# A change to a kernel

A Trainium2 kernel in Tile. Each change is traced through the code before it is run; then its result is given, and at the end why.

## The inputs

From the reference program:

~~~python
D_MODEL = 1024
BATCH = 1
SEQ = 512
DEPTH = 2
CHUNK = 64
N_MIXERS = 2
HEAD_SIZE = 64
N_HEADS = D_MODEL // HEAD_SIZE
D_FF = 4 * D_MODEL
CONV_WIDTH = 3
D_DECAY_LORA = 64
D_AAA_LORA = 64
D_MV_LORA = 32
D_GATE_LORA = 160
N_CONV_LAYERS = (DEPTH + 1) // 2
N_RWKV_LAYERS = DEPTH // 2
N_VRES = max(N_RWKV_LAYERS - 1, 0)
N_MOD = 6
NORM_EPS = 1e-6
GN_EPS = 64e-5
N_A_LAYERS = DEPTH // 2
N_B_LAYERS = DEPTH - N_A_LAYERS
GDN_HEADS = 8
GDN_DK = 128
GDN_DV = 128
GDN_KDIM = GDN_HEADS * GDN_DK
GDN_VDIM = GDN_HEADS * GDN_DV
QKV_DIM = 2 * GDN_KDIM + GDN_VDIM
GDN_PROJ_DIM = QKV_DIM + GDN_VDIM + 2 * GDN_HEADS
CONV_WIDTH_2 = 4
SB_HEADS = 8
SB_DH = D_MODEL // SB_HEADS
SB_DIM = SB_HEADS * SB_DH
Q_BLOCK = 128
D_FF_2 = -(-8 * D_MODEL // (3 * 256)) * 256
EPS = 1e-6
_drawn_inputs = setup_inputs
def setup_inputs(seed=0):
    out = dict(first_inputs(seed))
    for name, value in second_inputs(seed + 1).items():
        if name != "x":
            out[name + "_2"] = value
    return out
def setup_inputs(seed=0):
    import zlib
    import numpy as np
    out = dict(_drawn_inputs(seed))
    spreads = {}
    factors = {'rw_w1': 8.0,
     'rw_w2': 8.0,
     'rw_a0': 7.363,
     'rw_a1': 7.137,
     'rw_a2': 7.176,
     'rw_k_k': 2.97,
     'rw_ln_w': 7.011,
     'rw_ln_b': 8.0,
     'attn_norm_2': 5.245,
     'ffn_norm_2': 5.213,
     'gdn_o_gain_2': 8.0,
     'kv_norm_2': 24.507,
     'k_gain_2': 24.186,
     'sb_q_gain_2': 23.656}
    for name, (base, spread) in spreads.items():
        noise = np.random.default_rng([zlib.crc32(name.encode()), seed]).standard_normal(out[name].shape)
        drawn = base * np.exp(spread * noise) if base else spread * noise
        out[name] = __import__('jax').numpy.asarray(drawn.astype(out[name].dtype))
    for name, factor in factors.items():
        out[name] = (out[name] * factor).astype(out[name].dtype)
    return out
~~~

## The kernel

This version passes the check below. Parts that the changes do not touch are left out, as marked.

~~~python
from contextlib import ExitStack
import numpy as np
import concourse.bass as bass
import concourse.tile as tile
from concourse import mybir
from concourse._compat import with_exitstack
F32 = mybir.dt.float32
F32R = mybir.dt.float32r
AF = mybir.ActivationFunctionType
ALU = mybir.AluOpType
P = 128
S = 512
D = 1024
KD = 8
# ... lines 15 to 88 left out
def layout(I):
    I = {k: np.asarray(v) for k, v in I.items()}
    A = {}
# ... lines 92 to 126 left out
    A["rkv"] = np.concatenate([_blocks(I["rw_w_rkv"][0, i]) for i in range(3)], axis=0)
    A["rwo"] = _blocks(I["rw_w_o"][0])
# ... lines 129 to 131 left out
    l2 = np.zeros((KD, P, 512), np.float32)
    for m in range(KD):
        sl = slice(m * P, (m + 1) * P)
        for q in range(2):
            l2[m, 64 * q:64 * q + 64, :P] = I["rw_w2"][0][:, sl]
            l2[m, 64 * q:64 * q + 64, P:2 * P] = I["rw_a2"][0][:, sl]
        l2[m, :, 2 * P:3 * P] = I["rw_g2"][0][:P, sl]
        for q in range(3):
            l2[m, 32 * q:32 * q + 32, 3 * P:] = I["rw_g2"][0][P:, sl]
    A["l2"] = l2
# ... lines 142 to 151 left out
    A["sout"] = _blocks(I["sb_w_out_2"][0])
    A["fgu"] = np.concatenate(
        [_blocks(_cols(I["ffn_w_gu_2"][i][:, :FF], I["ffn_w_gu_2"][i][:, FF:])) for i in range(2)], axis=0)
    dn = []
    for i in range(2):
        for (a, n) in FCH:
            dn.append(_blocks(I["ffn_w_down_2"][i][a * P:(a + n) * P]).reshape(-1))
    A["fdn"] = np.concatenate(dn)
    return {k: np.ascontiguousarray(v) for k, v in A.items()}
FCH = ((0, 8), (8, 8), (16, 6))
NRAW = 4
# ... lines 163 to 168 stand in the diff
    def __init__(self, ctx, tc, A, out):
        self.ctx, self.tc, self.nc, self.A, self.out = ctx, tc, tc.nc, A, out
        self.const = ctx.enter_context(tc.tile_pool(name="const", bufs=1))
        self.wp = ctx.enter_context(tc.tile_pool(name="wp", bufs=3))
        self.pp = ctx.enter_context(tc.tile_pool(name="pp", bufs=1, space=bass.MemoryType.PSUM))
        nc = self.nc
        self.cst = self.const.tile([P, NCST], F32, name="cst")
        self.vec = self.const.tile([P, NVEC], F32, name="vec")
        nc.sync.dma_start(self.vec, A["vec"])
        self.fill = {}
        for n, w, val in (("onesD", P, 1.0 / D), ("ones1", P, 1.0), ("ones128", P, 1.0 / 128), ("eps6", 1, 1e-6),
# ... lines 180 to 182 left out
        self.x = [self.const.tile([P, S], F32, name=f"x{k}") for k in range(KD)]
# ... lines 184 to 186 left out
        self.sqtag = "t0"
    def C(self, n):
        if n in self.fill:
            return self.fill[n][:, :]
        o, w = CST[n]
        return self.cst[:, o:o + w] if o < NCST else self.cstg[:, o - NCST:o - NCST + w]
    def V(self, n, k=None):
        o = VEC[n]
        return self.vec[:, o:o + KD] if k is None else self.vec[:, o + k:o + k + 1]
    def phase(self, name):
        st = ExitStack()
        self.tmp = st.enter_context(self.tc.tile_pool(name="t" + name, bufs=2))
        return st
    def t(self, pool, tag, shape=(P, S), dt=F32, bufs=None):
        if tag in ("c0", "c1", "c2"):
            bufs = 1
        return pool.tile(list(shape), dt, tag=tag, name=tag, bufs=bufs)
    def ps(self, tag):
        return self.pp.tile([P, S], F32, tag=tag, name=tag, bufs=PSB[tag])
    def psa(self, tag="pA"):
        return self.ps("pA")
    def psm(self):
        return self.ps("mm")
    def wstream(self, src, kt=KD):
        nc = self.nc
        for ap in src:
            raw = self.t(self.wp, "raw", (P, KD, P), F32, NRAW)
            rv = raw[:, :kt, :]
            nc.sync.dma_start(rv, ap.rearrange("p (k c) -> p k c", k=kt))
            yield self.wsplit(rv, kt)
    def wsplit(self, rv, kt=KD, n=P):
        hi = self.t(self.wp, "whi", (P, KD, P), F32R, NSPL)[:, :kt, :n]
        lo = self.t(self.wp, "wlo", (P, KD, P), F32R, NSPL)[:, :kt, :n]
        self.split(rv, hi, lo)
        return hi, lo
    def mm(self, w, ahi, alo, ps=None, kt=KD, start=True, stop=True, msz=P):
        nc = self.nc
        hi, lo = w
        if ps is None:
            ps = self.psm()
        o = ps[:msz, :]
        for k in range(kt):
            for j, (a, b) in enumerate(((hi, ahi), (hi, alo), (lo, ahi))):
                nc.tensor.matmul(o, a[:, k, :], b[k], start=start and k == 0 and j == 0,
                                 stop=stop and k == kt - 1 and j == 2)
        return ps
    def mm2(self, ws, ahi, alo):
        nc = self.nc
        w = [next(ws), next(ws)]
        ps = [self.psm(), self.psm()]
        for k in range(KD):
            for q in range(2):
                hi, lo = w[q]
# ... lines 240 to 242 left out
    def tiles(self, ws, n, ahi, alo):
        for p in self.mm2(ws, ahi, alo):
            yield p
        for _ in range(n - 2):
            yield self.mm(next(ws), ahi, alo)
    def pmul(self, out, a, b, op=ALU.mult):
        self.nc.gpsimd.tensor_tensor(out, a, b, op)
    def split(self, src, hi, lo):
        self.nc.scalar.copy(hi, src)
        self.nc.vector.tensor_tensor(lo, src, hi.bitcast(F32), ALU.subtract)
    def acts(self, pool, tag, n=KD, bufs=None):
        hi = [self.t(pool, f"{tag}h{k}", (P, S), F32R, bufs) for k in range(n)]
        lo = [self.t(pool, f"{tag}l{k}", (P, S), F32R, bufs) for k in range(n)]
        return [h[:, :] for h in hi], [l[:, :] for l in lo]
    def ada_setup(self):
# ... lines 258 to 262 left out
        self.mod = [[self.const.tile([P, KD], F32, name=f"mod{i}{j}") for j in range(6)] for i in range(2)]
    def ada_job(self, i, j, b):
        nc = self.nc
        acc = self.t(self.tmp, "adacc", (P, 256))
        for kk in range(2):
            raw = self.t(self.wp, "raw", (P, KD, P), F32, NRAW).rearrange("p (k q) c -> p k (q c)", q=2)
# ... lines 269 to 276 left out
        ps = self.psa("adaps")
# ... lines 278 to 282 left out
        for _ in range(n):
            if self.pending:
                self.ada_job(*self.pending.pop(0))
    def sumsq(self, k, first):
        nc = self.nc
        if first:
            self.ss = self.t(self.const, "ss")
            nc.scalar.activation(self.ss, self.x[k], AF.Square)
        else:
            sq = self.t(self.tmp, self.sqtag)
            nc.scalar.activation(sq, self.x[k], AF.Square)
            (nc.vector if k == KD - 1 else nc.gpsimd).tensor_tensor(self.ss, self.ss, sq, ALU.add)
    def rstd(self, ps, eps, out=None, scale=-0.5, tag="t1"):
        nc = self.nc
        l = self.t(self.tmp, tag)
        nc.scalar.activation(l, ps, AF.Ln, bias=self.C(eps))
        r = out if out is not None else self.t(self.tmp, "t2" if tag == "t1" else "c2")
        nc.scalar.activation(r, l, AF.Exp, scale=scale)
# ... lines 301 to 304 left out
        nc.scalar.activation(t, r, AF.Square, scale=float(np.sqrt(0.5)))
        nc.vector.scalar_tensor_tensor(t, ps, eps, t, ALU.add, ALU.mult)
        nc.vector.scalar_tensor_tensor(r, t, 1.5, r, ALU.subtract, ALU.mult, reverse0=True)
        return r
    def norm_rstd(self, out=None):
        ps = self.psa("normps")
        self.nc.tensor.matmul(ps, self.C("onesD"), self.ss, start=True, stop=True)
        return self.rstd(ps, "eps6", out)
    def modulated(self, pool, i, j, tag, keep=None):
        nc = self.nc
        r = self.norm_rstd()
        sh, sc = self.mod[i][3 * j], self.mod[i][3 * j + 1]
        G = self.t(self.tmp, "G", (P, KD))
        nc.vector.scalar_tensor_tensor(G, sc, 1.0, self.V(f"norm_g{i}{j}"), ALU.add, ALU.mult)
        hi, lo = (None, None) if keep is not None else self.acts(pool, tag)
# ... lines 320 to 327 left out
    def gained(self, pool, gain, tag):
        nc = self.nc
        hi, lo = self.acts(pool, tag)
# ... lines 331 to 334 left out
    def add_x(self, ps, m, gate=None, last=None):
# ... lines 336 to 342 left out
    def conv_mixer(self):
        nc, A = self.nc, self.A
        with self.phase("cv"), self.tc.tile_pool(name="cv", bufs=1) as pool:
            h = self.modulated(pool, 0, 0, "h")
            yh, yl = self.acts(pool, "y")
            ws = self.tiles(self.wstream([A["cin"][b] for b in range(24)]), 24, *h)
# ... lines 349 to 351 left out
            for pr in range(4):
                cs = []
# ... lines 354 to 377 left out
    def out_proj(self, name, yh, yl, gate=None):
        ws = self.tiles(self.wstream([self.A[name][b] for b in range(8)]), 8, yh, yl)
        for m in range(KD):
            self.add_x(next(ws), m, gate, True)
            self.jobs()
    def out_proj2(self, name, pool, tag, Y, gate=None):
# ... lines 384 to 391 left out
        raw = self.t(self.wp, "raw", (P, KD, P), F32, NRAW)
        self.nc.sync.dma_start(raw, src[:, :, n * P:].rearrange("b p c -> p b c"))
        hi, lo = self.wsplit(raw)
# ... lines 395 to 398 left out
    def mlp(self, i):
        nc, A = self.nc, self.A
        with self.phase("mlp"), self.tc.tile_pool(name="mlp", bufs=1) as pool:
            h = self.modulated(pool, i, 1, "h")
            def up(q):
                hh, hl = self.acts(pool, "g", bufs=2)
                ws = self.tiles(self.wstream([A["mw1"][i * 32 + q * 8 + b] for b in range(8)]), 8, *h)
# ... lines 406 to 415 left out
            def down(q, g):
                ws = self.wstream([A["mw2"][(i * 4 + q) * 8 + b] for b in range(8)])
                for m in range(KD):
                    ps = self.mm(next(ws), *g)
                    self.add_x(ps, m, self.mod[i][5], q == 3)
# ... lines 421 to 428 left out
    def table(self, after=None, name="natural_log_exp_and_others"):
# ... lines 430 to 434 left out
    def inv_scratch(self, dp, n, bufs=2):
        nc = self.nc
        sc = []
        z = self.t(self.wp, "raw", (P, KD, P), F32, NRAW).rearrange("p k c -> p (k c)")[:64, :65]
        nc.gpsimd.memset(z, 0.0)
        for i in range(bufs):
            d1 = dp.tile([n * 65 * 64], F32, name=f"ivd{i}")
            d2 = dp.tile([n * 65 * 64], F32, name=f"ive{i}")
            nc.sync.dma_start(d2[:].rearrange("(n p c) -> p n c", n=n, p=64), z[:, None, :].to_broadcast([64, n, 65]))
            sc.append((d1, d2))
        return sc
    def inv_blocks(self, pool, sc, L, n):
        nc = self.nc
        d1, d2 = sc
        nb = 8 * n
        def diag(d):
            return d[:].rearrange("(u z) -> u z", z=1040)[:, 0:1024].rearrange("u (r k) -> u r k", k=64)[:, :, 0:16]
        def full(d, h):
            v = d[:].rearrange("(c z) -> c z", z=65 * 64)[:, 0:4096].rearrange("c (p k) -> p c k", k=64)
# ... lines 454 to 463 stand in the diff
        for j in range(15):
            k = 15 - j
            self.pmul(T16[:, :k, :j + 1], M[:, j, j + 1:][:, :, None].to_broadcast([nb, k, j + 1]),
                      X16[:, j, :j + 1][:, None, :].to_broadcast([nb, k, j + 1]))
            self.pmul(X16[:, j + 1:, :j + 1], X16[:, j + 1:, :j + 1], T16[:, :k, :j + 1], ALU.add)
            yield None
        nc.sync.dma_start(diag(d2), X16)
        X = self.t(pool, "ivX", (P, n, 64), bufs=2)
        for h in range(2):
            nc.sync.dma_start(X[HALF[h]], full(d2, h))
        yield X
    def inv64(self, pool, L, X, XF):
        nc = self.nc
        tt, mmul = nc.vector.tensor_tensor, nc.tensor.matmul
        n = X.shape[1]
        XT = self.t(pool, "ivXT", (P, n, 64))
        def f2(t):
            return t.rearrange("p n c -> p (n c)")
        def bank():
            return self.ps("pB")[:, 0:64 * n].rearrange("p (n c) -> p n c", n=n)
        nc.vector.transpose(f2(XT), f2(X))
        yield
        for b in (16, 32):
            pt = bank()
            for q in range(n):
                for h in range(2):
                    mmul(pt[HALF[h], q], L[h][:, q], X[HALF[h], q], start=True, stop=True)
            yield
            Tm = self.t(pool, "ivT", (P, n, 64))
            tt(Tm, pt, self.C(f"sv{b}")[:, None, :].to_broadcast([P, n, 64]), ALU.mult)
            yield
            p2 = bank()
            for q in range(n):
                for h in range(2):
                    mmul(p2[HALF[h], q], Tm[HALF[h], q], XT[HALF[h], q], start=True, stop=True)
            yield
            if b == 16:
                tt(XT, XT, p2, ALU.add)
# ... lines 502 to 505 left out
    def inv_dbl(self, pool, L1, LT, LB, n, XF):
        nc = self.nc
        tt = nc.vector.tensor_tensor
# ... lines 509 to 515 left out
        self.pmul(XT, L1, self.C("id64")[:, None, :].to_broadcast([P, n, 64]), ALU.add)
        flip(X, XT)
        b = 2
        while b <= 32:
            pt, p2 = halves(self.ps("pB"))
            msk = self.C(f"lv{b}").rearrange("p (h c) -> p h c", h=2)[:, None, :, :].to_broadcast([P, n, 2, 64])
            T = self.t(pool, "ivT", (P, n, 2, 64))
            for q in range(n):
                nc.tensor.matmul(pt[:, q], LB[:, q], X[:, q], start=True, stop=True)
            tt(T, pt[:, :, None, :].to_broadcast([P, n, 2, 64]), msk, ALU.mult)
            for q in range(n):
                nc.tensor.matmul(p2[:, q], T[:, q].rearrange("p h c -> p (h c)"), XT[:, q], start=True, stop=True)
            if b == 32:
                p1, pe = halves(self.ps("pB"))
                for q in range(n):
                    nc.tensor.matmul(p1[0:64, q], XT[0:64, q], T[0:64, q, 0, :], start=True, stop=True)
                tt(X[0:64], X[0:64], p1[0:64], ALU.add)
            if b < 32:
                tt(XT, XT, p2, ALU.add)
                flip(X, XT)
            else:
                for h in range(2):
                    pr = slice(64 * h, 64 * h + 64)
                    tt(XF[pr, :, pr], XT[pr], p2[pr], ALU.add)
            b *= 2
        for q in range(n):
            nc.tensor.matmul(p1[64:P, q], LT[0:64, q, 64:P], X[0:64, q], start=True, stop=True)
        nc.scalar.copy(X[64:P], p1[64:P])
        for q in range(n):
            nc.tensor.matmul(pe[0:64, q], X[64:P, q], XF[64:P, q, 64:P], start=True, stop=True)
        nc.scalar.copy(XF[0:64, :, 64:P], pe[0:64])
# ... lines 547 to 571 stand in the diff
        rr = self.norm_rstd()
        sh, scl = self.mod[1][0], self.mod[1][1]
        G = self.t(self.tmp, "G", (P, KD))
# ... lines 575 to 597 stand in the diff
                raw = self.t(self.wp, "raw", (P, KD, P), F32, NRAW)[:, :, :n]
                nc.sync.dma_start(raw, A["l1"][:, :, c0:c0 + n])
                w.append(self.wsplit(raw, KD, n))
                c0 += n
            for k in range(KD):
                hi, lo = (self.t(pool, "lx" + x, (P, S), F32R, 2) for x in "hl")
                mixk(j, k, hi, lo)
                for n, (wh, wl), o in zip(ns, w, ps):
                    for q, (a, b) in enumerate(((wh, hi), (wh, lo), (wl, hi))):
                        nc.tensor.matmul(o[:n, :], a[:, k, :], b, start=start and k == 0 and q == 0,
                                         stop=stop and k == KD - 1 and q == 2)
        def small(f, src):
            t = self.t(self.tmp, "t1")
            act(t[0:64, :], src, f)
            o = self.t(keep, f"t{f}", (P, S), F32R)
            nc.scalar.copy(o[0:64, :], t[0:64, :])
            tt(o[64:P, :], t[0:64, :], o[0:64, :].bitcast(F32), ALU.subtract)
            return o
        def kout(m, ps):
            nc.scalar.copy(K[m], ps)
            sq = self.t(self.tmp, "t0")
            act(sq, K[m], AF.Square, scale=self.V("k_k", m))
            pk = self.psa()
# ... lines 621 to 660 stand in the diff
        DEC = float(np.exp(-0.5))
        one65 = self.t(pool, "one65", (P, 8, 65))
        nc.gpsimd.memset(one65, 1.0)
        nc.gpsimd.memset(one65[:, :, 0:1], 0.0)
        omk = self.t(pool, "omk", (P, KD))
        ts(omk, self.V("k_a"), -1.0, 1.0, ALU.mult, ALU.add)
        def T(tag, shape=(P, S), bufs=1, dt=F32):
            return self.t(pool, tag, shape, dt, bufs)
        def v3(t):
# ... lines 670 to 683 stand in the diff
            for nm, T2, c0, o in (("w", Tw, 0, lw[:, :, 1:65]), ("a", Ta, P, a)):
                ps = self.ps("pB")
                mmul(ps, wh[:, c0:c0 + P], T2, start=True, stop=False)
                mmul(ps, wl[0:64, c0:c0 + P], T2[0:64, :], start=False, stop=True)
                e = T("e")
                ts(e, ps, self.V(nm + "0", m), -40.0, ALU.add, ALU.max)
                act(e, e, AF.Exp, scale=-1.0)
                act(e, e, AF.Ln, bias=self.C("one"))
                act(o, v3(e), AF.Exp, scale=-1.0)
            cs = T("cs", (P, 8, 65))
            nc.vector.tensor_tensor_scan(f2(cs), f2(one65), f2(lw), 0.0, ALU.mult, ALU.add)
            cm = T("cm", (P, 8, 65))
            self.pmul(cm, cs, cs[:, :, 32:33].to_broadcast([P, 8, 65]), ALU.subtract)
            ep, em = lw, cs[:, :, 0:64]
            act(ep, cm, AF.Exp, scale=-DEC)
            act(em, cm[:, :, 1:65], AF.Exp, scale=DEC)
            tt(fc[:, 0:7, m], cm[:, 0:7, 64], cm[:, 1:8, 0], ALU.subtract)
            nb = T("nb", (P, 8, 64))
            nc.scalar.copy(nb, nrm[:, m, :][:, :, None].to_broadcast([P, 8, 64]))
            pn = self.psa()
            for c in range(4):
                nc.tensor.transpose(pn[:, c * P:(c + 1) * P], f2(nb[:, 2 * c:2 * c + 2]), self.C("ident"))
            kk = nb
            stt(kk, v3(K[m]), self.V("k_k", m), v3(pn), ALU.mult, ALU.mult)
            k2 = T("k2", (P, 8, 64), 2)
            act(k2, a, AF.Identity, scale=self.V("k_a", m), bias=omk[:, m:m + 1])
            self.pmul(k2, k2, v3(K[m]))
            ar, kb = T("ar", (P, 8, 2, 64), 2), T("kb", (P, 8, 2, 64))
            stt(ar[:, :, 0, :], kk, -1.0, ep[:, :, 0:64], ALU.mult, ALU.mult)
            self.pmul(a, kk, a)
            tt(kb[:, :, 0, :], a, em, ALU.mult)
            self.pmul(kb[:, :, 1, :], k2, em)
            lo, hi = HALF
            nc.sync.dma_start(dr["kb"][hi, :, m], kb[hi])
            for i in range(2):
                nc.sync.dma_start(dr["kb"][lo, :, m, i], kb[lo, :, 1 - i])
            return ep, k2, ar
        def rest(m, ep, k2, ar):
            r = self.mm(next(wr), *mr)
            tt(ar[:, :, 1, :], v3(r), ep[:, :, 1:65], ALU.mult)
            nc.sync.dma_start(dr["ar"][:, :, m], ar)
            bo = T("bo")
# ... lines 726 to 767 stand in the diff
            return x.rearrange("p a t -> p (a t)")
        def heads(ms):
            return [(m, h, HALF[h], HALF[1 - h]) for m in ms for h in range(2)]
        def grp(g):
            return range(4 * g, 4 * g + 4), slice(4 * g, 4 * g + 4)
        def loads(c):
# ... lines 774 to 786 stand in the diff
            O = d["O"] = [T(f"O{h}", (P, KD, 2, 64), NB) for h in range(2)]
            for g in range(2):
                ms, sl = grp(g)
                pg = [self.psa(), self.psa()]
                for m, h, r, _ in heads(ms):
                    mmul(pg[h][:, (m % 4) * P:(m % 4 + 1) * P], f2(KB[r, m]), f2(AR[r, m]), start=True, stop=True)
                yield
                for h in range(2):
                    tt(O[h][:, sl].rearrange("p m a t -> p m (a t)"), pg[h].rearrange("p (m x) -> p m x", m=4),
                       self.C("ms")[:, None, :].to_broadcast([P, 4, P]), ALU.mult)
                yield
        def tokens(c):
            d = t[c]
            NN = d["NN"] = [T(f"NN{h}", bufs=2) for h in range(2)]
            pt = [hc(self.psa()) for _ in range(2)]
            for m, h, r, _ in heads(range(KD)):
                nc.tensor.transpose(pt[h][:, m], f2(d["KB"][r, m]), self.C("ident")[r, r])
            yield
            for h in range(2):
                nc.scalar.copy(NN[h], pt[h])
            yield
        def lts(c):
            O = t[c]["O"]
            return [O[1][HALF[0], :, 0, :], O[0][HALF[1], :, 0, :]]
        def blocks(c):
            for X in self.inv_blocks(pool, sc[c % 2], lts(c), KD):
                yield
            t[c]["X"] = X
        def inverse(c):
            XF = t[c]["XF"] = T("XF", bufs=2)
            yield from self.inv64(pool, lts(c), t[c]["X"], XF)
        def chain(c):
            d = t[c]
            AR, O, UV, NN, XF = d["AR"], d["O"], d["UV"], d["NN"], d["XF"]
            S0 = t["S"] if c else None
            p1, p2 = hc(self.psm()), hc(self.psm())
            rhs = T("rhs")
            Sn = T("S", bufs=2)
            for g in range(2):
                ms, sl = grp(g)
                for m in ms:
                    for _, h, r, w in heads([m]):
                        if c:
                            mmul(p1[w, m], AR[r, m, 0], S0[r, m], start=True, stop=False)
                    for _, h, r, w in heads([m]):
                        mmul(p1[w, m], O[h][r, m, 0], UV[h][r, m], start=c == 0, stop=True)
                yield
                nc.scalar.copy(rhs[:, sl], p1[:, sl])
            yield
            for g in range(2):
                ms, sl = grp(g)
                for m, h, r, w in heads(ms):
                    mmul(p2[w, m], XF[w, m], rhs[w, m], start=True, stop=True)
                yield
                nc.scalar.copy(UV[0][HALF[1], sl], p2[HALF[1], sl])
                nc.vector.tensor_copy(UV[1][HALF[0], sl], p2[HALF[0], sl])
            yield
            p3 = hc(self.psm())
            if c < 7:
                for g in range(2):
                    ms, sl = grp(g)
                    for m, h, r, w in heads(ms):
                        mmul(p3[r, m], NN[h][:, m], UV[h][:, m], start=True, stop=True)
                    yield
                    f = fc[:, c, sl][:, :, None].to_broadcast([P, 4, 64])
                    if c:
                        tt(Sn[:, sl], p3[:, sl], S0[:, sl], ALU.add)
# ... lines 854 to 856 left out
                yield
            py = d["y"] = hc(self.ps("pC"))
            for m in range(KD):
                for _, h, r, w in heads([m]):
                    mmul(py[r, m], UV[h][:, m], O[h][:, m, 1], start=True, stop=c == 0)
                for _, h, r, w in heads([m]):
                    if c:
                        mmul(py[r, m], S0[r, m], AR[r, m, 1], start=False, stop=True)
                if m == 3:
                    yield
            t["S"] = Sn
# ... lines 868 to 878 stand in the diff
            yc = self.t(self.tmp, "c0")
            tt(yc, py, rr, ALU.mult)
            yield
# ... lines 882 to 889 stand in the diff
            gens = list(gens)
            while gens:
                for g in list(gens):
                    if next(g, self) is self:
                        gens.remove(g)
# ... lines 895 to 916 stand in the diff
                                                                   space=bass.MemoryType.DRAM) as dp:
            self.cstg = self.t(pool, "cstg", (P, NCSTG - NCST))
            nc.sync.dma_start(self.cstg, A["cst"][:, NCST:])
            rb = self.t(pool, "rfin")
            self.norm_rstd(rb)
            fa = self.t(pool, "fa", (P, KD))
            nc.vector.tensor_tensor(fa, self.V("final_g"), self.V("attn_norm0"), ALU.mult)
            ah, al = self.gained(pool, lambda k: fa[:, k:k + 1], "a")
            for k in range(KD):
                nc.vector.scalar_tensor_tensor(self.x[k], self.x[k], self.V("final_g", k), rb, ALU.mult, ALU.mult)
                self.sumsq(k, k == 0)
            r12 = self.t(pool, "r12")
            self.norm_rstd(r12)
            nc.vector.tensor_tensor(r12, r12, rb, ALU.mult)
            w = self.t(pool, "gab", (P, KD, 16))
            nc.sync.dma_start(w, A["gab"])
            wh = self.t(pool, "gabh", (P, KD, 16), F32R)
            wl = self.t(pool, "gabl", (P, KD, 16), F32R)
            self.split(w[:, :, :], wh[:, :, :], wl[:, :, :])
            ps = self.mm((wh, wl), ah, al, msz=16)
            ab = self.t(pool, "ab", (16, S))
            nc.vector.tensor_tensor(ab, ps[:16, :], r12[:16, :], ALU.mult)
            pt = self.psa("gt")
            for c in range(4):
                nc.tensor.matmul(pt[:, c * 16:(c + 1) * 16], ab[:, c * P:(c + 1) * P], self.C("ident")[:16, :16],
                                 start=True, stop=True)
            nat = self.t(pool, "gnat", (P, 4, 16))
            nc.scalar.copy(nat, pt[:, :64].rearrange("p (c h) -> p c h", c=4))
# ... lines 945 to 950 left out
            nc.vector.tensor_tensor(z, nat[:, :, 8:16], hd[:, None, 8:16].to_broadcast([P, 4, 8]), ALU.add)
# ... lines 952 to 954 left out
            pt = self.psa("gt")
# ... lines 956 to 974 left out
            O = [self.t(pool, f"o{k}") for k in range(KD)]
            ws = self.wstream([A["gin"][b] for b in range(32)])
# ... lines 977 to 986 left out
    def softplus(self, out, z, pool, tag, shape, zlin=None):
# ... lines 988 to 990 left out
        nc.scalar.activation(e, e, AF.Exp, scale=-1.0)
# ... lines 992 to 998 left out
        nc.scalar.activation(e, e, AF.Exp, scale=-1.0)
        nc.scalar.activation(e, e, AF.Ln, bias=self.C("one")[:n])
        nc.scalar.activation(e, e, AF.Exp, scale=-1.0)
# ... lines 1002 to 1005 left out
    def gdn_head(self, pool, hd, ws, ah, al, r12, pads, rows, XT, beta, ngc, kdc, O):
        nc = self.nc
        tt, stt, ts = nc.vector.tensor_tensor, nc.vector.scalar_tensor_tensor, nc.vector.tensor_scalar
        def T(tag, shape=(P, S), bufs=1):
            return self.t(pool, tag, shape, F32, bufs)
        def v3(a):
            return a.rearrange("p (c t) -> p c t", c=4)
# ... lines 1013 to 1040 left out
        ps = self.mm(next(ws), ah, al)
# ... lines 1042 to 1045 left out
        kb = T("kb")
# ... lines 1047 to 1056 left out
        pk, pv = self.psa("pkt"), self.psa("pvt")
# ... lines 1058 to 1076 left out
        po = self.ps("pO")
# ... lines 1078 to 1080 left out
            pp = self.ps("pC")
# ... lines 1082 to 1107 left out
        pn = self.ps("pC")
# ... lines 1109 to 1112 left out
    def ffn(self, i, last=False):
        nc, A = self.nc, self.A
        with self.phase("ffn"), self.tc.tile_pool(name="ffn", bufs=1) as pool:
            rb = self.t(pool, "rb")
            ah, al = self.gained(pool, lambda k: self.V(f"ffn_norm{i}", k), "a")
            self.norm_rstd(rb)
            ws = self.tiles(self.wstream([A["fgu"][i * 44 + b] for b in range(44)]), 44, ah, al)
            def up(n):
                hh, hl = self.acts(pool, "g", bufs=2)
                for m in range(n):
                    pg, pu = next(ws), next(ws)
# ... lines 1124 to 1153 left out
    def sb(self):
        nc, A, tc = self.nc, self.A, self.tc
        with self.phase("sb"), tc.tile_pool(name="sb", bufs=1) as pool:
            kh, kl = self.gained(pool, lambda k: self.V("kv_norm", k), "kv")
            qh, ql = self.gained(pool, lambda k: self.V("attn_norm1", k), "qa")
            rb = self.t(pool, "rb")
# ... lines 1160 to 1165 left out
            O = [self.t(pool, f"o{k}") for k in range(KD)]
            ws = self.wstream([A["skvq"][b] for b in range(24)])
# ... lines 1168 to 1170 left out
    def sb_head(self, pool, h, ws, ka, qa, rb, qg, O):
        nc = self.nc
        tt, stt = nc.vector.tensor_tensor, nc.vector.scalar_tensor_tensor
        def T(tag, shape=(P, S), bufs=1):
            return self.t(pool, tag, shape, F32, bufs)
# ... lines 1176 to 1187 left out
        ps = self.mm(next(ws), *ka)
# ... lines 1189 to 1191 left out
        pv = self.psa("pv")
# ... lines 1193 to 1197 left out
        po = self.ps("pO")
# ... lines 1199 to 1201 left out
        for i in range(3, -1, -1):
            n = S - i * P
            sl = slice(i * P, S)
            pz = self.ps("pB")
# ... lines 1206 to 1211 left out
            sh, sl_ = (self.t(pool, "sph" + x, (P, S), F32R, 2) for x in "hl")
            self.split(sp[:, :n], sh[:, :n], sl_[:, :n])
            pc = self.ps("pC")
# ... lines 1215 to 1236 left out
    def run(self, phases=None):
        self.start = self.phase("st")
        nc = self.nc
        on = (lambda n: phases is None or n in phases)
        self.ada_setup()
        self.table(self.last_act)
        jord = (1, 0, 2, 3, 4, 5)
        order = [(i, j, b) for i in range(2) for j in jord for b in range(4)]
        self.pending = order
        for k in range(KD):
            self.sumsq(k, k == 0)
        if on("conv") or on("mlp0"):
            self.jobs(8)
            nc.sync.dma_start(self.cst, self.A["cst"][:, 0:NCST])
        else:
            self.pending = self.pending[24:] if on("rwkv") or on("mlp1") else []
            nc.sync.dma_start(self.cst, self.A["cst"][:, 0:NCST])
            self.jobs(24)
        if not on("conv"):
            if on("mlp0"):
                self.jobs(16)
            if on("rwkv"):
                self.jobs(24)
        self.start.close()
        if on("conv"):
            self.conv_mixer()
        if on("mlp0"):
            self.mlp(0)
        if on("rwkv"):
            self.rwkv()
        if on("mlp1"):
            self.mlp(1)
        if on("gdn"):
            self.gdn()
        if on("ffn0"):
            self.ffn(0, last=phases is not None and "ffn1" not in phases and "sb" not in phases)
        if on("sb"):
            self.sb()
        if on("ffn1"):
            self.ffn(1, True)
        elif not (phases is not None and phases[-1] == "ffn0"):
            for k in range(KD):
                self.nc.sync.dma_start(self.out[k], self.x[k])
# ... lines 1280 to 1297 left out
~~~

## The check

Each version is built for the chip and then run in the instruction-level simulator with its race detector on. The run must end, and the outputs must be finite and agree with the reference within bounds. A version can fail by a data race, a semaphore race, a deadlock, NaN or inf, wrong values, a read of memory that it has not written, or a refusal by the build. The simulator fills memory that was never written with NaN and refuses most reads of bytes that still belong to an earlier tile. Tile gives a tile its slot at its first write; tiles of one tag take their slots in the order in which the code first writes them, while other ready work may be reordered; a deadlock over slots is found when the kernel is built.

## Change 1, to the kernel above

~~~diff
--- before.py
+++ after.py
@@ -163,6 +163,8 @@
 NSPL = 2
 PSB = {"mm": 2, "pA": 2, "pB": 2, "pC": 1, "pO": 1}
 HALF = (slice(0, 64), slice(64, P))
+TH = S // 2
+TOK = (slice(0, TH), slice(TH, S))
 class Ctx:
     pass
 class Kern:
@@ -454,10 +456,10 @@
             return v[:, n * h:n * h + n]
         for h in range(2):
             nc.sync.dma_start(full(d1, h), L[h])
-        M = self.t(pool, "ivM", (nb, 16, 16), bufs=2)
+        M = self.t(pool, "ivM", (nb, 16, 16))
         nc.sync.dma_start(M, diag(d1))
         yield None
-        X16 = self.t(pool, "ivX16", (nb, 16, 16), bufs=2)
+        X16 = self.t(pool, "ivX16", (nb, 16, 16))
         T16 = self.t(pool, "ivT16", (nb, 16, 16))
         nc.gpsimd.memset(X16, 0.0)
         nc.gpsimd.memset(X16.rearrange("p i j -> p (i j)")[:, 0:256:17], 1.0)
@@ -547,25 +549,27 @@
     def rwkv(self):
         nc, A, tc = self.nc, self.A, self.tc
         with ExitStack() as outer:
+            def pool(name, st=None, side=None):
+                return (st or outer).enter_context(tc.tile_pool(name=name, bufs=1, side=side, reuse_waits="tile"))
             dp = outer.enter_context(tc.tile_pool(name="rd", bufs=1, space=bass.MemoryType.DRAM))
             dr = {n: dp.tile(sh, F32, name="s" + n) for n, sh in (
-                ("ar", [P, 8, KD, 2, 64]), ("kb", [P, 8, KD, 2, 64]), ("v", [4, P, 2, KD, 64]),
-                ("g1", [P, 8, KD, 64]), ("g2", [P, 8, KD, 64]))}
+                ("ar", [P, 8, KD, 2, 64]), ("kb", [P, 8, KD, 2, 64]))}
+            for n, sh in (("v", [2, P, 2, KD, 64]), ("g1", [P, 4, KD, 64]), ("g2", [P, 4, KD, 64])):
+                dr[n] = [dp.tile(sh, F32, name=f"s{n}{i}") for i in range(2)]
             sc = self.inv_scratch(dp, 16)
-            keep = outer.enter_context(tc.tile_pool(name="rk", bufs=1))
-            fc = self.t(keep, "fc", (P, 8, KD))
-            with tc.tile_pool(name="rm", bufs=1) as mix:
-                with self.phase("ra"), tc.tile_pool(name="ra", bufs=1) as pool:
-                    f = self.rwkv_first(mix, pool)
-                with self.phase("rf"), tc.tile_pool(name="rf", bufs=1) as pool:
+            fc = self.t(pool("rk"), "fc", (P, 8, KD))
+            half = [ExitStack() for _ in range(2)]
+            late = [pool(f"rv{i}", half[i], "right") for i in (1, 0)][::-1]
+            with ExitStack() as st:
+                mix = pool("rm", st)
+                with self.phase("ra"), ExitStack() as s2:
+                    f = self.rwkv_first(mix, pool("ra", s2), late)
+                with self.phase("rf"), ExitStack() as s2:
                     self.table(self.last_act)
-                    self.rwkv_factors(pool, dr, fc, *f)
-            yk = outer.enter_context(tc.tile_pool(name="ry", bufs=1))
-            Y = [self.t(yk, "y" + x, (P, KD, S), F32R) for x in "hl"]
-            with self.phase("rb"), tc.tile_pool(name="rb", bufs=1) as pool:
-                self.wkv(pool, dr, sc, fc, Y)
-                self.out_proj("rwo", *[[y[:, k, :] for k in range(KD)] for y in Y], self.mod[1][2])
-    def rwkv_first(self, keep, pool):
+                    self.rwkv_factors(pool("rf", s2), dr, fc, *f)
+            K, mv, Tg, Tg2 = f[0], f[3], *f[-2:]
+            self.wkv(pool, half, dr, sc, fc, K, mv, Tg, Tg2)
+    def rwkv_first(self, keep, pool, late):
         nc, A = self.nc, self.A
         tt, stt, ts = nc.vector.tensor_tensor, nc.vector.scalar_tensor_tensor, nc.vector.tensor_scalar
         act = nc.scalar.activation
@@ -575,23 +579,30 @@
         stt(G, scl, 1.0, self.V("norm_g10"), ALU.add, ALU.mult)
         h = [self.t(pool, f"hh{k}", (P, S + 1)) for k in range(KD)]
         xx = [self.t(pool, f"xx{k}") for k in range(KD)]
-        mv, mr = self.acts(keep, "mv"), self.acts(keep, "mr")
+        mr = self.acts(keep, "mr")
+        mv = [[[self.t(late[i], f"m{x}{k}", (P, TH), F32R) for k in range(KD)] for x in "hl"] for i in range(2)]
         nrm = self.t(keep, "nrm", (P, KD, 8))
-        K = [self.t(keep, f"k{m}") for m in range(KD)]
+        K = [self.t(late[1], f"k{m}") for m in range(KD)]
         def mixk(j, k, hi, lo):
             t = self.t(self.tmp, "t3")
             stt(t, xx[k], self.V(f"mu{j}", k), h[k][:, 1:], ALU.mult, ALU.add)
-            self.split(t, hi, lo)
-        def mix(j, mx):
-            for k in range(KD):
-                mixk(j, k, mx[0][k], mx[1][k])
+            nc.scalar.copy(hi, t)
+            (nc.gpsimd if k % 2 else nc.vector).tensor_tensor(lo, t, hi.bitcast(F32), ALU.subtract)
+        def mixv(j, k):
+            t = self.t(self.tmp, "t3")
+            stt(t, xx[k], self.V(f"mu{j}", k), h[k][:, 1:], ALU.mult, ALU.add)
+            for i in range(2):
+                nc.scalar.copy(mv[i][0][k], t[:, TOK[i]])
+            for i in range(2):
+                (nc.gpsimd if i else nc.vector).tensor_tensor(mv[i][1][k], t[:, TOK[i]], mv[i][0][k].bitcast(F32),
+                                                              ALU.subtract)
         for k in range(KD):
             nc.gpsimd.memset(h[k][:, 0:1], 0.0)
             xn = self.t(self.tmp, "t0")
             self.pmul(xn, self.x[k], rr)
             act(h[k][:, 1:], xn, AF.Identity, bias=sh[:, k:k + 1], scale=G[:, k:k + 1])
             (tt if k % 2 else nc.gpsimd.tensor_tensor)(xx[k], h[k][:, :S], h[k][:, 1:], ALU.subtract)
-            mixk(2, k, mv[0][k], mv[1][k])
+            mixv(2, k)
         def lora(j, c0, ns, ps, start=True, stop=True):
             w = []
             for n in ns:
@@ -621,40 +632,50 @@
             for c in range(4):
                 nc.tensor.matmul(pk[:, 2 * c:2 * c + 2], sq[:, c * P:(c + 1) * P], self.C("hsel"), start=True, stop=True)
             ts(nrm[:, m, :], pk[:, 0:8], 1e-24, None, ALU.max)
-        ws = self.tiles(self.wstream([A["rkv"][8 + b] for b in range(8)]), 8, *mv)
+        ws = self.wstream([A["rkv"][8 + b] for b in range(8)])
+        def ktile(m):
+            w = next(ws)
+            ps = self.psm()
+            for i in range(2):
+                self.mm(w, *mv[i], ps=ps[:, TOK[i]])
+            kout(m, ps)
         for m in range(2):
-            kout(m, next(ws))
+            ktile(m)
         pw = self.ps("pB")
         lora(1, 0, (P,), (pw,), stop=False)
-        kout(2, next(ws))
+        ktile(2)
         lora(4, P, (P,), (pw,), start=False)
-        kout(3, next(ws))
+        ktile(3)
         Tw, Ta = small(AF.Tanh, pw[0:64, :]), small(AF.Copy, pw[64:P, :])
         pg, pg2 = self.ps("pB"), self.ps("pC")
         lora(5, 2 * P, (P, 32), (pg, pg2))
-        kout(4, next(ws))
+        ktile(4)
         t = self.t(self.tmp, "t1")
         sig = [act(t, pg, AF.Sigmoid)]
-        Tg = [self.t(keep, "tg" + x, (P, S), F32R) for x in "hl"]
-        self.split(t[:, :], *[g[:, :] for g in Tg])
+        Tg = [[self.t(late[i], "tg" + x, (P, TH), F32R) for x in "hl"] for i in range(2)]
+        for i in range(2):
+            self.split(t[:, TOK[i]], *Tg[i])
         t = self.t(self.tmp, "t1")
         sig.append(act(t[0:32, :], pg2[0:32, :], AF.Sigmoid))
-        Tg2 = self.t(keep, "tg2", (P, S), F32R)
-        nc.scalar.copy(Tg2[0:32, :], t[0:32, :])
-        nc.scalar.copy(Tg2[64:96, :], t[0:32, :])
-        tt(Tg2[32:64, :], t[0:32, :], Tg2[0:32, :].bitcast(F32), ALU.subtract)
-        kout(5, next(ws))
-        mix(0, mr)
+        Tg2 = [self.t(late[i], "tg2", (P, TH), F32R) for i in range(2)]
+        for i in range(2):
+            nc.scalar.copy(Tg2[i][0:32, :], t[0:32, TOK[i]])
+            nc.scalar.copy(Tg2[i][64:96, :], t[0:32, TOK[i]])
+            tt(Tg2[i][32:64, :], t[0:32, TOK[i]], Tg2[i][0:32, :].bitcast(F32), ALU.subtract)
+        ktile(5)
+        for k in range(KD):
+            mixk(0, k, mr[0][k], mr[1][k])
         for m in range(6, 8):
-            kout(m, next(ws))
+            ktile(m)
         with ExitStack() as es:
             for i in sig:
                 es.enter_context(self.tc.issue_after(i.ins))
             self.last_act = act(nrm[:, :, :], nrm[:, :, :], AF.Sqrt)
         nc.vector.reciprocal(nrm[:, :, :], nrm[:, :, :])
-        mix(3, mv)
+        for k in range(KD):
+            mixv(3, k)
         return K, nrm, mr, mv, Tw, Ta, Tg, Tg2
-    def rwkv_factors(self, pool, dr, fc, K, nrm, mr, mv, Tw, Ta, Tg, Tg2):
+    def rwkv_factors(self, pool, dr, fc, K, nrm, mr, mv, Tw, Ta, *_):
         nc, A = self.nc, self.A
         tt, stt, ts = nc.vector.tensor_tensor, nc.vector.scalar_tensor_tensor, nc.vector.tensor_scalar
         act, mmul = nc.scalar.activation, nc.tensor.matmul
@@ -670,14 +691,8 @@
             return t.rearrange("p (c t) -> p c t", c=8)
         def f2(t):
             return t.rearrange("p c t -> p (c t)")
-        def w2(m, c0):
-            raw = self.t(self.wp, "raw", (P, KD, P), F32, NRAW).rearrange("p k c -> p (k c)")[:, :256]
-            nc.sync.dma_start(raw, A["l2"][m][:, c0:c0 + 256])
-            hl = [T(f"l2{x}", (P, 256), 2, F32R) for x in "hl"]
-            self.split(raw, *hl)
-            return hl
         def keys(m):
-            wh, wl = w2(m, 0)
+            wh, wl = self.narrow(pool, m, 0, 2)
             lw = T("lw", (P, 8, 65), 2)
             nc.gpsimd.memset(lw[:, :, 0:1], 0.0)
             a = T("a", (P, 8, 64))
@@ -726,42 +741,66 @@
             stt(v3(bo), v3(r), self.V("r_k", m), k2, ALU.mult, ALU.mult)
             pb = self.psa()
             mmul(pb, self.C("bd1"), bo, start=True, stop=True)
-            wh, wl = w2(m, 256)
-            pg = self.ps("pC")
-            for q, (a, b) in enumerate(((wh, Tg[0]), (wh, Tg[1]), (wl, Tg[0]))):
-                mmul(pg, a[:, 0:P], b, start=q == 0, stop=False)
-            nc.vector.tensor_copy(wh[64:96, P:], wl[64:96, P:].bitcast(F32))
-            mmul(pg, wh[0:96, P:], Tg2[0:96, :], start=False, stop=True)
-            g1 = T("g1")
-            act(g1, pg, AF.Copy, scale=self.V("ln_w", m))
-            nc.sync.dma_start(dr["g1"][:, :, m], v3(g1))
-            vps = self.mm(next(wv), *mv)
-            v = T("v")
-            nc.scalar.copy(v, vps)
-            g2 = T("g2")
-            tt(g2, pb, v, ALU.mult)
-            stt(g2, g2, self.V("ln_b", m), pg, ALU.add, ALU.mult)
-            nc.sync.dma_start(dr["g2"][:, :, m], v3(g2))
-            pt = self.ps("pO")
-            for q in range(4):
-                mmul(pt[:, q * P:(q + 1) * P], v[:, q * P:(q + 1) * P], self.C("bdc"), start=True, stop=True)
-            vt = T("vt")
-            nc.scalar.copy(vt, pt)
-            for q in range(4):
-                nc.sync.dma_start(dr["v"][q][:, :, m], vt[:, q * P:(q + 1) * P].rearrange("p (h f) -> p h f", h=2))
-        wr, wv = (self.wstream([A["rkv"][n * 8 + b] for b in range(8)]) for n in (0, 2))
+            nc.scalar.copy(K[m], pb)
+        wr = self.wstream([A["rkv"][b] for b in range(8)])
         nxt = keys(0)
         for m in range(KD):
             cur, nxt = nxt, keys(m + 1) if m < KD - 1 else None
             rest(m, *cur)
         act(fc[:, 0:7, :], fc[:, 0:7, :], AF.Exp, scale=-DEC)
-    def wkv(self, pool, dr, sc, fc, Y):
+    def narrow(self, pool, m, c0, bufs):
+        raw = self.t(self.wp, "raw", (P, KD, P), F32, NRAW).rearrange("p k c -> p (k c)")[:, :256]
+        self.nc.sync.dma_start(raw, self.A["l2"][m][:, c0:c0 + 256])
+        hl = [self.t(pool, f"l2{x}", (P, 256), F32R, bufs) for x in "hl"]
+        self.split(raw, *hl)
+        return hl
+    def values(self, pool, ws, i, m, dr, pb, mv, Tg, Tg2):
+        nc = self.nc
+        mmul = nc.tensor.matmul
+        w = next(ws)
+        wh, wl = self.narrow(pool, m, 256, 1)
+        nc.vector.tensor_copy(wh[64:96, P:], wl[64:96, P:].bitcast(F32))
+        yield
+        ps = self.ps("pB")
+        vps, pg = ps[:, :TH], ps[:, TH:]
+        for k in range(KD):
+            for j, (a, b) in enumerate(((0, 0), (0, 1), (1, 0))):
+                mmul(vps, w[a][:, k, :], mv[i][b][k], start=k == 0 and j == 0, stop=k == KD - 1 and j == 2)
+            yield
+        for q, (a, b) in enumerate(((wh[:, 0:P], Tg[i][0]), (wh[:, 0:P], Tg[i][1]), (wl[:, 0:P], Tg[i][0]),
+                                    (wh[0:96, P:], Tg2[i][0:96, :]))):
+            mmul(pg, a, b, start=q == 0, stop=q == 3)
+        yield
+        def T(tag, bufs=1):
+            return self.t(pool, tag, (P, TH), F32, bufs)
+        def v3(t):
+            return t.rearrange("p (c t) -> p c t", c=4)
+        v, g1, g2, vt = T("v", 2), T("g1"), T("g2"), T("vt")
+        nc.scalar.copy(v, vps)
+        nc.scalar.activation(g1, pg, AF.Copy, scale=self.V("ln_w", m))
+        nc.sync.dma_start(dr["g1"][i][:, :, m], v3(g1))
+        self.pmul(g2, pb[m][:, TOK[i]], v)
+        nc.vector.scalar_tensor_tensor(g2, g2, self.V("ln_b", m), pg, ALU.add, ALU.mult)
+        nc.sync.dma_start(dr["g2"][i][:, :, m], v3(g2))
+        pt = self.ps("pB")
+        for q in range(2):
+            mmul(pt[:, q * P:(q + 1) * P], v[:, q * P:(q + 1) * P], self.C("bdc"), start=True, stop=True)
+        yield
+        nc.scalar.copy(vt, pt[:, :TH])
+        for q in range(2):
+            nc.sync.dma_start(dr["v"][i][q][:, :, m], vt[:, q * P:(q + 1) * P].rearrange("p (h f) -> p h f", h=2))
+        yield
+    def wkv(self, mkpool, half, dr, sc, fc, pb, mv, Tg, Tg2):
         nc = self.nc
         tt = nc.vector.tensor_tensor
         mmul = nc.tensor.matmul
         t = {}
+        end = ExitStack()
+        pool = mkpool("rb", end)
+        pool2 = []
         def T(tag, shape=(P, KD, 64), bufs=1):
-            return self.t(pool, tag, shape, F32, bufs)
+            return self.t(pool2[0] if tag in ("UV0", "UV1", "g1", "g2", "NN0", "NN1", "rhs", "S") else pool,
+                          tag, shape, F32, bufs)
         def hc(ps):
             return ps.rearrange("p (m c) -> p m c", c=64)
         def f2(x):
@@ -774,13 +813,13 @@
             AR, KB = T("AR", (P, KD, 2, 64), NB), T("KB", (P, KD, 2, 64), 2)
             nc.sync.dma_start(KB, dr["kb"][:, c])
             nc.sync.dma_start(AR, dr["ar"][:, c])
-            UV = [T(f"UV{h}", bufs=2) for h in range(2)]
+            t[c] = dict(AR=AR, KB=KB)
+        def vloads(c):
+            i = c // 4
+            UV = t[c]["UV"] = [T(f"UV{h}", bufs=2) for h in range(2)]
             for h in range(2):
-                nc.sync.dma_start(UV[h][HALF[h]], dr["v"][c // 2][HALF[c % 2], h])
-            g = [T(f"g{i}", bufs=2) for i in (1, 2)]
-            for i in range(2):
-                nc.sync.dma_start(g[i], dr[f"g{i + 1}"][:, c])
-            t[c] = dict(AR=AR, KB=KB, UV=UV, g=g)
+                nc.sync.dma_start(UV[h][HALF[h]], dr["v"][i][c // 2 % 2][HALF[c % 2], h])
+            yield
         def gram(c):
             d = t[c]
             AR, KB = d["AR"], d["KB"]
@@ -868,11 +907,14 @@
             yield
         def norm(c):
             d = t.pop(c)
-            py, g = f2(d["y"]), [f2(x) for x in d["g"]]
+            g = [f2(T(f"g{i}")) for i in (1, 2)]
+            for i in range(2):
+                nc.sync.dma_start(g[i], f2(dr[f"g{i + 1}"][c // 4][:, c % 4]))
+            py = f2(d["y"])
             sq = self.t(self.tmp, "c1")
             nc.scalar.activation(sq, py, AF.Square)
             yield
-            pv = self.ps("pO")
+            pv = self.psa()
             mmul(pv, self.C("bdm"), sq, start=True, stop=True)
             yield
             rr = self.rstd(pv, "epsg", tag="c1")
@@ -882,8 +924,21 @@
             self.pmul(yc, yc, g[0])
             self.pmul(yc, yc, g[1], ALU.add)
             yield
-            cs = slice(64 * c, 64 * c + 64)
-            self.split(hc(yc), *[y[:, :, cs] for y in Y])
+            cs = slice(64 * (c % 4), 64 * (c % 4) + 64)
+            self.split(hc(yc), *[y[:, :, cs] for y in Y[c // 4]])
+            yield
+        def oproj(i, b):
+            w = next(wo)
+            yield
+            ps = self.ps("pB")[:, :TH]
+            for k in range(KD):
+                for j, (a, y) in enumerate(((0, 0), (0, 1), (1, 0))):
+                    mmul(ps, w[a][:, k, :], Y[i][y][:, k, :], start=k == 0 and j == 0, stop=k == KD - 1 and j == 2)
+                yield
+            x = self.x[b][:, TOK[i]]
+            nc.vector.scalar_tensor_tensor(x, ps, self.mod[1][2][:, b:b + 1], x, ALU.mult, ALU.add)
+            if i:
+                self.sumsq(b, b == 0)
             yield
         NB = 3
         def run(*gens):
@@ -895,22 +950,53 @@
         def seq(*gens):
             for g in gens:
                 yield from g
+        wv = self.wstream([self.A["rkv"][16 + b] for b in range(8)] * 2)
+        wo = self.wstream([self.A["rwo"][b] for b in range(8)] * 2)
+        Y = [None, None]
+        def vals(i, ms):
+            for m in ms:
+                yield from self.values(work[0], wv, i, m, dr, pb, mv, Tg, Tg2)
+        def outs(i, bs):
+            for b in bs:
+                yield from oproj(i, b)
+        work = [mkpool("rw0", half[0], "right")]
+        self.sqtag = "c0"
         for c in range(-2, 9):
-            if c < 0:
-                loads(c + 2)
-            elif c + 2 < 8:
+            if c == 0:
+                half[0].close()
+                work[0] = mkpool("rw1", half[1], "right")
+                end.enter_context(self.phase("rb"))
+                pool2.append(mkpool("rc", end))
+                Y[0] = [self.t(pool2[0], "y" + x, (P, KD, TH), F32R) for x in "hl"]
+                run(vloads(0), tokens(0))
+            if c == 4:
+                half[1].close()
+                Y[1] = [self.t(mkpool("ry", end, "right"), "y" + x, (P, KD, TH), F32R) for x in "hl"]
+            if c + 2 < 8:
                 loads(c + 2)
             st = []
             if 0 <= c < 8:
                 st.append(chain(c))
+            if 0 <= c < 7:
+                st.append(tokens(c + 1))
             if 0 <= c - 1 < 8:
-                st.append(norm(c - 1))
+                st.append(seq(norm(c - 1), outs(0, range(2))) if c == 4 else norm(c - 1))
             if 0 <= c + 1 < 8:
                 st.append(inverse(c + 1))
             if 0 <= c + 2 < 8:
                 st.append(seq(gram(c + 2), blocks(c + 2)))
-                st.append(tokens(c + 2))
+            if c < 0:
+                st.append(vals(0, range(4 * c + 8, 4 * c + 12)))
+            elif c < 4:
+                st.append(seq(vals(1, range(2 * c, 2 * c + 2)), vloads(c + 1)))
+            elif 4 < c < 8:
+                st.append(outs(0, range(2 * c - 8, 2 * c - 6)))
+            if 4 <= c < 7:
+                st.append(vloads(c + 1))
             run(*st)
+        run(outs(1, range(KD)))
+        self.sqtag = "t0"
+        end.close()
     def gdn(self):
         nc, A, tc = self.nc, self.A, self.tc
         with self.phase("gd"), tc.tile_pool(name="gd", bufs=1) as pool, tc.tile_pool(name="gdd", bufs=1,
~~~

### Trace

**Step 1. The hunks.**
- `TH = 256`, `TOK`: two token halves.
- `inv_blocks`: `ivM` and `ivX16` go from 2 slots to 1.
- `rwkv`: pools gain `side` and `reuse_waits="tile"`; DRAM `v`, `g1`, `g2` are split per half; right-side pools `rv1`, `rv0`; the separate `out_proj` call goes.
- `rwkv_first`: `mv`, `Tg`, `Tg2` per half, `K` in `late[1]`; `mixv`; `ktile` fills one `mm` bank in two column halves; some subtractions move to gpsimd.
- `rwkv_factors`: value and gate work leaves; `K[m]` is overwritten with the bonus sum.
- `narrow`, `values`: half-width work through `pB`.
- `wkv`: pools `rb`, `rc`, `rw0`, `rw1`, `ry`; `vloads`, later `tokens`, norm on `pA`, `oproj`, a new schedule.

**Step 2. Pool order.** The right side opens `rv1`, then `rv0` (the list is reversed, so `late[0]` is `rv0`), then `rw0` inside `half[0]`. At c = 0 `half[0].close()` pops `rw0`, `rv0`; `rw1` goes over `rv1`. At c = 4 `rw1`, `rv1` pop and `ry` opens. The left side holds `rk`, `rb`, the `rb` phase, `rc`, and `end` closes them in reverse. Each side is last-in first-out.

**Step 3. Is anything read after its pool closes?** `mv[0]`, `Tg[0]`, `Tg2[0]` are read only by `vals(0, ...)`: c = -2 gives m 0..3, c = -1 gives 4..7, and `run` drains both before the close. `vals(1, range(2c, 2c+2))` at c = 0..3 covers 0..7, and `rv1` with `K` closes at 4. The 16 blocks of `wv` match the 16 calls in order. `mr`, `nrm`, `Tw`, `Ta` stay in `rm`, last used by the factors.

**Step 4. Does `self.tmp` get used while no phase is open?** At c = -2 and -1 the generators are `vals`, `gram`, `blocks`, `inverse`. Their printed lines use `pool`, `work[0]`, `wp` and PSUM. `norm` first runs at c = 1, after `end.enter_context(self.phase("rb"))`. The names sent to `pool2[0]` are first asked for after it is appended. Nothing reads too early.

**Step 5. `K` as bonus store.** `rest(m)` ends in `nc.scalar.copy(K[m], pb)`. `keys(m)` is the last reader of the key in `K[m]`, and it is emitted before `rest(m)`; `keys(m+1)` reads another tile. `values` then reads `pb[m][:, TOK[i]]` on gpsimd, from SBUF, which that engine may reach.

**Step 6. Two groups in one bank.** `ktile` runs 24 matmuls into columns 0:256, then 24 into 256:512, each with its own start. The Trainium skill's PSUM page says the first-matmul flag clears written bits over the whole bank and not data; the first half is finished, so it is not added to again. `values` does likewise: `vps` ends with `stop=k == KD - 1 and j == 2` before `pg` starts. Could the scheduler slip `pg` between? Two TensorE instructions on one tensor's bank keep queue order. `oproj` has one group.

**Step 7. Data of the recurrence.**
- c = 0: `run(vloads(0), tokens(0))` sets `UV` and `NN` before `chain(0)` reads `d["UV"]`.
- c = 2: `tokens(3)` and `vloads(3)` serve c = 3; `dr["v"][0]` index 3//2 % 2 = 1, rows `HALF[1]`.
- c = 3: `vloads(4)` stands in `seq` after the last `vals(1, ...)`, so the DRAM bytes are written earlier in code.
- c = 6: `vloads(7)`. At 7 no load is asked for.

`v` has shape `[2, P, 2, KD, 64]`, and q in 0..1 writes both. `g1` is `[P, 4, KD, 64]`, written per m and read at `c % 4`. All indices agree.

**Step 8. Slots of `KB`, `AR`, `O`, `UV`.** `loads(c + 2)` reuses `KB`'s slot of c; `tokens(c)` was emitted in trip c-1 and `gram(c)` in c-2. `AR` and `O` have 3, displacing c-1, whose chain is done. `UV(c+1)` and `NN(c+1)` displace c-1. `ivM` and `ivX16` at one slot serve one block pass a trip; the next load waits for gpsimd reads emitted a trip earlier.

**Step 9. Can `pB` deadlock?** `values` holds a `pB` bank over about nine yields while `inverse` asks for more, two slots in all. `inverse` can wait for the slot that `values` holds; release needs only `values`' own matmuls, `v`, `g1` and `g2`, none dependent on the waiting tile. They are ready work and may be scheduled past it. `inverse`'s printed lines free `pt` in the step that makes `Tm`, before `p2`. `values` asks for its `pt` only after its readers of `ps` are emitted. No cycle closes. Lines 502 to 505 are left out.

**Step 10. `pA`.** `tokens` takes two, `gram` two, then `norm` one. The `tokens` copies need `NN` slots freed in the last trip; the `gram` products need `O` slots also free. `norm` waits behind them and feeds neither. `chain(c)`'s `py` on `pC` waits for `norm(c-1)`, which wants nothing from `chain(c)`.

**Step 11. Output projection.** Block pairs run at c = 4 (after `norm(3)` in `seq`), 5, 6, 7; then `outs(1, range(KD))` after `norm(7)`: 16 blocks of `wo`. `Y[1]` is allocated at c = 4 and first written by `norm(4)` at c = 5. `sumsq` runs for i = 1 only, when both halves of `x[b]` are updated, and b = 0 opens `ss`. The tag `c0` exists in the open phase. The old path also called `self.jobs()`. Is modulation work left for it? The no-conv path runs 8 + 16 jobs for layer 0 and 24 before rwkv, which suggests none; the bodies of `mlp` and `conv_mixer` are left out.

**Step 12. Operands.** The gpsimd subtractions read SBUF `t` and `hi.bitcast(F32)`. `stt` with `pg`, and with `ps` in `oproj`, has one PSUM input. `Tg2` rows 0:96 are all written by three copies. Legal.

**Step 13. Space.** In `rwkv_first` 54 + 36 KiB replaces the same 90. At c = 0..3 the left holds roughly 59 (`rb`) + 6 + 42 (`rc`), the right 35 + 7: about 149 KiB, against some 147 in `rwkv_first`, which fitted. With `x`, `ss` and `wp` (50) that is about 199, plus constants whose widths are left out. The exact total cannot be formed, but growth over the old peak is near 2 KiB.

**Step 14. Weighing.** No printed line gives a fault. The riskiest new access is `vloads(4)` reading `dr["v"][1]`, closed by `seq(vals(1, ...), vloads(c + 1))`. What remains are space at c = 0 and the pool options' semantics. The forecast is a pass.

Verdict before the run: it passes the check (chance of passing: 77 in 100).

### Result

The version passed the check.

## Why change 1 passed

A near version read memory that it had not written, or went out of bounds:

~~~text
RuntimeError: Attempt to read data for sbuf tensor yh_7078 (id: 1207) accessed memory that's potentially conflicting with
  - ar_6286 (line 205, id: 1097)
~~~

From that version to this one:

~~~diff
--- before.py
+++ after.py
@@ -981,5 +981,5 @@
                 st.append(tokens(c + 1))
             if 0 <= c - 1 < 8:
-                st.append(norm(c - 1))
+                st.append(seq(norm(c - 1), outs(0, range(2))) if c == 4 else norm(c - 1))
             if 0 <= c + 1 < 8:
                 st.append(inverse(c + 1))
@@ -990,5 +990,5 @@
             elif c < 4:
                 st.append(seq(vals(1, range(2 * c, 2 * c + 2)), vloads(c + 1)))
-            elif c < 8:
+            elif 4 < c < 8:
                 st.append(outs(0, range(2 * c - 8, 2 * c - 6)))
             if 4 <= c < 7:
~~~

The easiest place to break is c = 4, where the first output-projection blocks read all 256 columns of `Y[0]`, although `norm(3)` still has to write the last quarter: `cs = slice(64 * (c % 4), 64 * (c % 4) + 64)` gives columns 192:256. This version holds because `seq(norm(c - 1), outs(0, range(2))) if c == 4` drains `norm(3)` first, and `elif 4 < c < 8` keeps a second `outs` out of that trip.

In the near version `elif c < 8` put `outs(0, range(0, 2))` beside `norm(3)` in `run`. `oproj` issues its k = 0 matmuls in its second step. `norm` reaches its `self.split(...)` into `Y` only in its fifth printed step. So block 0's matmuls for k = 0 to 2 stood in the code before the write. Tile orders accesses as the code emits them, so it could only make the write follow the read.

The message fits: a read of `yh_7078` met bytes last held by `ar_6286`. That this is the factors' `ar` tile, and that the unwritten columns are 192:256, is likely; the message names no columns. The rule, that bytes of an earlier tile may not be read, comes from the check. On a chip such a read would take stale data (not run).

The trace in hindsight. The forecast was right. Step 11 decided it in passing, with "after `norm(3)` in `seq`"; step 14 instead ranked `vloads(4)` as the riskiest access.

Step 8: "`tokens(c)` was emitted in trip c-1" is false for c = 0: `run(vloads(0), tokens(0))` stands in trip 0, still before `loads(2)`. Step 10: "`gram` two" should be four, two per group, and "`norm` waits behind them" holds only for the first pair, since the second is requested after `norm`'s `pv`. Step 2: `end` does not close `rk`, which `outer` entered. Step 3: `mv[0]` is not read only by `vals(0, ...)`; `ktile` reads it too, in `rwkv_first`, well before the pool closes. Step 12: rows 0:96 of `Tg2` are written by two copies and a subtraction, not three copies. None of these alters the outcome.

The pass settles, for the simulator, the open doubts on space, the pool options and the PSUM slots. Steps 9, 11 and 13 rested partly on left-out lines.

To carry over. When a projection is interleaved with the generators that fill its operand, check that the generator writing the last slice is drained before the first matmul reading the whole tile is emitted, since Tile orders by emission.
